# A change to a kernel

A Trainium2 kernel in Tile for eight cores. Each change is traced through the code before it is run; then its result is given, and at the end why.

## The inputs

From the reference program:

~~~python
D_MODEL = 1024
BATCH = 1
SEQ = 2048
DEPTH = 1
M_HEADS = 4
M_DH = D_MODEL // 8
M_W = M_HEADS * M_DH
M_CHUNK = 64
CONV_K = 4
F_HEADS = 8
F_DH = D_MODEL // 16
F_W = F_HEADS * F_DH
Q_BLOCK = 128
D_MIX = M_W + F_W
EPS = 1e-6
SPLITS = (M_W, M_W, M_W, M_W, M_W, M_HEADS, M_HEADS,
          F_W, F_W, F_W, F_W, F_HEADS)
SPLIT_IDX = [int(s) for s in np.cumsum(SPLITS)[:-1]]
D_IN = int(sum(SPLITS))
kernel_name = "hymba_mlstm_fox_adaln_layer"
_drawn_inputs = setup_float32
def setup_float32(seed: int = 0) -> dict:
    key = jax.random.key(0)
    ks = jax.random.split(key, 16)
    f32 = jnp.float32
    x = jax.random.normal(ks[0], (BATCH, SEQ, D_MODEL), f32)
    c = jax.random.normal(ks[1], (BATCH, D_MODEL), f32)
    norm_g = 1.0 + 0.02 * jax.random.normal(ks[2], (DEPTH, D_MODEL), f32)
    w_ada = 0.5 * D_MODEL ** -0.5 * jax.random.normal(ks[3], (DEPTH, D_MODEL, 3 * D_MODEL), f32)
    b_ada = 0.02 * jax.random.normal(ks[4], (DEPTH, 3 * D_MODEL), f32)
    w_in = D_MODEL ** -0.5 * jax.random.normal(ks[5], (DEPTH, D_MODEL, D_IN), f32)
    conv_w = CONV_K ** -0.5 * jax.random.normal(ks[6], (DEPTH, CONV_K, 2 * M_W), f32)
    conv_b = 0.01 * jax.random.normal(ks[7], (DEPTH, 2 * M_W), f32)
    b_igate = 0.1 * jax.random.normal(ks[8], (DEPTH, M_HEADS), f32)
    b_fgate_m = (jnp.linspace(3.0, 6.0, M_HEADS, dtype=f32)[None, :]
                 + 0.1 * jax.random.normal(ks[9], (DEPTH, M_HEADS), f32))
    mlstm_norm_g = 1.0 + 0.02 * jax.random.normal(ks[10], (DEPTH, M_W), f32)
    b_fgate_f = (jnp.linspace(1.0, 5.0, F_HEADS, dtype=f32)[None, :]
                 + 0.1 * jax.random.normal(ks[11], (DEPTH, F_HEADS), f32))
    fox_qnorm_g = 1.0 + 0.02 * jax.random.normal(ks[12], (DEPTH, F_DH), f32)
    fox_knorm_g = 1.0 + 0.02 * jax.random.normal(ks[13], (DEPTH, F_DH), f32)
    w_out = D_MIX ** -0.5 * jax.random.normal(ks[14], (DEPTH, D_MIX, D_MODEL), f32)
    return {"x": x, "c": c, "norm_g": norm_g, "w_ada": w_ada, "b_ada": b_ada,
            "w_in": w_in, "conv_w": conv_w, "conv_b": conv_b, "b_igate": b_igate,
            "b_fgate_m": b_fgate_m, "mlstm_norm_g": mlstm_norm_g, "b_fgate_f": b_fgate_f,
            "fox_qnorm_g": fox_qnorm_g, "fox_knorm_g": fox_knorm_g, "w_out": w_out}
def setup_float32(seed=0):
    import zlib
    import numpy as np
    out = dict(_drawn_inputs(seed))
    spreads = {}
    factors = {'norm_g': 6.396,
     'b_ada': 2.937,
     'conv_b': 64.0,
     'b_igate': 64.0,
     'mlstm_norm_g': 29.023,
     'fox_qnorm_g': 8.0,
     'fox_knorm_g': 8.0}
    for name, (base, spread) in spreads.items():
        noise = np.random.default_rng([zlib.crc32(name.encode()), seed]).standard_normal(out[name].shape)
        drawn = base * np.exp(spread * noise) if base else spread * noise
        out[name] = __import__('jax').numpy.asarray(drawn.astype(out[name].dtype))
    for name, factor in factors.items():
        out[name] = (out[name] * factor).astype(out[name].dtype)
    return out
def setup_inputs():
    return {k: jnp.asarray(v).astype(jnp.bfloat16) for k, v in setup_float32(0).items()}
~~~

## The kernel

This version passes the check below.

~~~python
import math
import concourse.bass as bass
from concourse import mybir
ACT = mybir.ActivationFunctionType
ALU = mybir.AluOpType
AX = mybir.AxisListType
BF = mybir.dt.bfloat16
F32 = mybir.dt.float32
P = 128
PAD = 4
GROUPS = [list(range(8))]
NEG = -1.0e30
EPS = 1e-6
LNS = math.log(1.0 / math.sqrt(128.0))
def input_shard_spec():
    ax = ("core_a", "core_b", "hbm")
    return {"w_ada": (None, None, ax), "b_ada": (None, ax)}
def kernel(tc, ins, outs):
    nc = tc.nc
    out = outs[0]
    pid = nc.partition_id()
    par = pid % 2
    hd = pid // 2
    V, S, G, T = nc.vector, nc.scalar, nc.gpsimd, nc.tensor
    from contextlib import ExitStack
    with ExitStack() as es:
        sb = es.enter_context(tc.sbuf_pool(name="sb", bufs=1))
        big = es.enter_context(tc.sbuf_pool(name="big", bufs=1))
        w1 = es.enter_context(tc.sbuf_pool(name="w1", bufs=1))
        xhp = es.enter_context(tc.sbuf_pool(name="xhp", bufs=2))
        q2p = es.enter_context(tc.sbuf_pool(name="q2p", bufs=16))
        wk = es.enter_context(tc.sbuf_pool(name="wk", bufs=2))
        ps = es.enter_context(tc.psum_pool(name="ps", bufs=2))
        ps1 = es.enter_context(tc.psum_pool(name="ps1", bufs=1))
        def mm_tile(name="mm"):
            return ps.tile([P, 512], F32, tag="mm", name=name)
        def s_tile(dt=F32, name="S"):
            return ps.tile([P, 2048 if dt == BF else 1024], dt, tag="S", name=name)
        def tp_tile(dt, name="tp"):
            return ps1.tile([P, 1024 if dt == BF else 512], dt, tag="tp", name=name)
        dinfo = mybir.DependencyInfo(mybir.DependencyClass.Sync, mybir.DependencyReason.DATA)
        rows = sb.tile([32, P], BF, name="rows")
        crows = sb.tile([16, P], BF, name="crows")
        wa = w1.tile([P, 8, 384], BF, tag="wa", name="wa")
        xo = w1.tile([P, 2, 1024], BF, tag="A", name="xo")
        wf = w1.tile([P, 8, 266], BF, tag="wf", name="wf")
        wm = sb.tile([P, 8, 384], BF, name="wm")
        wqk = sb.tile([P, 8, 256], BF, name="wqk")
        wo = sb.tile([P, 8, 512], BF, name="wo")
        hraw = big.tile([P, 2, 8, 1024], BF, tag="big", name="hraw")
        hown = sb.tile([P, 8, 1024], BF, name="hown")
        gq = sb.tile([P, 64], BF, name="gq")
        gk = sb.tile([P, 64], BF, name="gk")
        gm_ = sb.tile([P, P], BF, name="gm_")
        gbb = sb.tile([P, 3], BF, name="gbb")
        gb = sb.tile([P, 3], F32, name="gb")
        xs = sb.tile([P, 4, 512], BF, name="xs")
        win = ins["w_in"][0].rearrange("(k p) c -> p k c", p=P)
        for h in range(2):
            nc.sync.dma_start(out=xo[:, h, :], in_=ins["x"][0, bass.ds(pid * 128 + 1024 * h, 128), :])
        nc.scalar.dma_start(out=rows[0:8, :], in_=ins["c"][0].rearrange("(k p) -> k p", p=P))
        nc.sync.dma_start(out=wa[:], in_=ins["w_ada"][0].rearrange("(k p) c -> p k c", p=P))
        nc.scalar.dma_start(out=rows[8:16, :], in_=ins["norm_g"][0].rearrange("(k p) -> k p", p=P))
        nc.scalar.dma_start(out=rows[16:19, :], in_=ins["b_ada"][0].rearrange("(k p) -> k p", p=P))
        for s in range(4):
            nc.sync.dma_start(out=wf[:, :, 64 * s:64 * s + 64], in_=win[:, :, bass.ds(pid * 64 + 2568 + 512 * s, 64)])
        nc.sync.dma_start(out=wf[:, :, 256:257], in_=win[:, :, bass.ds(pid + 4616, 1)])
        nc.sync.dma_start(out=wf[:, :, 257:265], in_=win[:, :, 2560:2568])
        nc.sync.dma_start(out=gq[:], in_=ins["fox_qnorm_g"][0:1, :].broadcast_to([P, 64]))
        nc.sync.dma_start(out=gk[:], in_=ins["fox_knorm_g"][0:1, :].broadcast_to([P, 64]))
        for q in range(2):
            nc.sync.dma_start(out=crows[4 * q:4 * q + 4, :], in_=ins["conv_w"][0, :, bass.ds(hd * 128 + 512 * q, 128)])
            nc.sync.dma_start(out=crows[8 + q:9 + q, :], in_=ins["conv_b"][0:1, bass.ds(hd * 128 + 512 * q, 128)])
        nc.sync.dma_start(out=gbb[:, 0:1], in_=ins["b_fgate_f"][0:1, bass.ds(pid, 1)].broadcast_to([P, 1]))
        nc.sync.dma_start(out=gbb[:, 1:2], in_=ins["b_igate"][0:1, bass.ds(hd, 1)].broadcast_to([P, 1]))
        nc.sync.dma_start(out=gbb[:, 2:3], in_=ins["b_fgate_m"][0:1, bass.ds(hd, 1)].broadcast_to([P, 1]))
        def after(dep):
            def ld(o, i):
                d = nc.sync.dma_start(out=o, in_=i)
                tc.add_manual_dep(d.ins, dep.ins.name, dinfo, reason="load after the exchange")
            return ld
        def late_loads(dep):
            ld = after(dep)
            for s in range(2):
                ld(wqk[:, :, 128 * s:128 * s + 128], win[:, :, bass.ds(hd * 128 + 512 * s, 128)])
            ld(hown[:], hraw[:, bass.ds(par, 1)].rearrange("p o r t -> p (o r) t"))
            for s, o in enumerate((1024, 1536, 2048)):
                ld(wm[:, :, 128 * s:128 * s + 128], win[:, :, bass.ds(hd * 128 + o, 128)])
            ld(gm_[:], ins["mlstm_norm_g"][0:1, bass.ds(hd * 128, 128)].broadcast_to([P, P]))
            ld(wo[:], ins["w_out"][0].rearrange("(k p) c -> p k c", p=P)[:, :, bass.ds(par * 512, 512)])
            for j in range(4):
                ld(xs[:, j, :], ins["x"][0, bass.ds(hd * 128 + 512 * j, 128), bass.ds(par * 512, 512)])
        idf = sb.tile([P, P], F32, name="idf")
        idb = sb.tile([P, P], BF, name="idb")
        maskS = sb.tile([P, P], BF, name="maskS")
        maskT = sb.tile([P, P], BF, name="maskT")
        maskL = sb.tile([P, P], F32, name="maskL")
        tri = sb.tile([P, P], F32, name="tri")
        ones = sb.tile([P, P], F32, name="ones")
        mhalf = sb.tile([P, 32], F32, name="mhalf")
        sel = sb.tile([8, 8, P], F32, name="sel")
        tab = sb.tile([P, 2], F32, name="tab")
        flag = sb.tile([P, 1], F32, name="flag")
        V.memset(ones[:], 1.0)
        V.memset(idf[:], 0.0)
        G.affine_select(out=idf[:], in_=idf[:], compare_op=ALU.not_equal, fill=1.0, base=0,
                        pattern=[[-1, P]], channel_multiplier=1)
        def more_constants():
            V.memset(maskS[:], 0.0)
            G.affine_select(out=maskS[:], in_=maskS[:], compare_op=ALU.is_ge, fill=NEG, base=0,
                            pattern=[[-1, P]], channel_multiplier=1)
            V.memset(maskT[:], 0.0)
            G.affine_select(out=maskT[:], in_=maskT[:], compare_op=ALU.is_ge, fill=NEG, base=0,
                            pattern=[[1, P]], channel_multiplier=-1)
            V.memset(maskL[:], LNS)
            G.affine_select(out=maskL[:], in_=maskL[:], compare_op=ALU.is_ge, fill=NEG, base=0,
                            pattern=[[1, P]], channel_multiplier=-1)
            G.affine_select(out=tri[:], in_=ones[:], compare_op=ALU.is_ge, fill=0.0, base=0,
                            pattern=[[1, P]], channel_multiplier=-1)
            V.memset(sel[:], 0.0)
            late(G.affine_select(out=sel[:], in_=sel[:], compare_op=ALU.not_equal, fill=1.0, base=0,
                            pattern=[[-1, 8], [0, P]], channel_multiplier=1), pows[1])
        ss = sb.tile([P, 2], F32, name="ss")
        rr = sb.tile([P, 2], F32, name="rr")
        xT = w1.tile([P, 2, 1024], BF, tag="xT", name="xT")
        xhs = {}
        pows = []
        def late(d, dep):
            tc.add_manual_dep(d.ins, dep.ins.name, dinfo, reason="not before it is needed")
            return d
        def prep_a(h):
            junk = wk.tile([P, 1024], BF, tag="junk", name="junk")
            S.activation(junk[:], xo[:, h, :], ACT.Square, accum_out=ss[:, h:h + 1])
        def prep_b(h):
            V.tensor_scalar(rr[:, h:h + 1], ss[:, h:h + 1], 1.0 / 1024, EPS, ALU.mult, ALU.add)
            pows.append(G.tensor_tensor(rr[:, h:h + 1], rr[:, h:h + 1], mhalf[:, 0:1], ALU.pow))
            xhs[h] = xhp.tile([P, 1024], BF, tag="xh", name="xh")
            V.tensor_scalar(xhs[h][:], xo[:, h, :], rr[:, h:h + 1], None, ALU.mult)
        def prep_c(h):
            tp = s_tile(BF, "tpx")
            for k in range(8):
                T.transpose(tp[:, k * P:(k + 1) * P], xhs[h][:, k * P:(k + 1) * P], idb[:])
            return tp
        def prep_d(h, tp):
            V.tensor_copy(xT[:, h, 0:512], tp[:, 0:512])
            S.copy(xT[:, h, 512:1024], tp[:, 512:1024])
            with tc.collective(replica_groups=GROUPS, shared_outs=[hraw[:, h]], sems=1, stream="fo"[h]) as cc:
                nx = cc.remote_dma_broadcast_einops(hraw[:, h], xT[:, h], remote_sem=cc.sems[0],
                                                    repeat="R p f -> S p R f")
                last = cc.last_trigger
                cc.wait_inc(cc.sems[0], nx, acquire=[hraw[:, h]])
            return last
        cols = sb.tile([P, 19], F32, name="cols")
        modl = sb.tile([P, 3], F32, name="modl")
        moda = sb.tile([P, 8, 3], F32, name="moda")
        mod = moda[:].rearrange("p r c -> p (r c)")
        cT = sb.tile([P, 8], BF, name="cT")
        av = sb.tile([P, 8], F32, name="av")
        ug = sb.tile([P, 16, 10], F32, name="ug")
        us = {}
        shb = sb.tile([P, 8, 2], BF, name="shb")
        wfs = w1.tile([P, 8, 266], BF, tag="wfs", name="wfs")
        Bf = sb.tile([P, 265], F32, name="Bf")
        bp = mm_tile("bp")
        def bias_rows(c0, w, n, dst, na=2):
            for k in range(8):
                for a in range(na):
                    T.matmul(dst[:, 0:n], shb[:, k, a:a + 1].broadcast_to([P, P]), w[:, k, c0:c0 + n],
                             start=(k == 0 and a == 0), stop=(k == 7 and a == na - 1))
        with tc.manual_schedule(engines={mybir.EngineType.PE, mybir.EngineType.Activation, mybir.EngineType.DVE}):
            V.tensor_copy(idb[:], idf[:])
            tp = tp_tile(BF)
            T.transpose(tp[:, 0:8], rows[0:8, :], idb[0:8, 0:8])
            V.tensor_copy(cT[:], tp[:, 0:8])
            V.memset(mhalf[:], -0.5)
            V.memset(tab[:, 0:1], 0.0)
            V.memset(tab[:, 1:2], 1.0)
            prep_a(0)
            prep_a(1)
            prep_b(0)
            t0 = prep_c(0)
            prep_d(0, t0)
            mp = mm_tile()
            for ct in range(3):
                for k in range(8):
                    T.matmul(mp[:, ct:ct + 1], wa[:, k, ct * P:(ct + 1) * P], cT[:, k:k + 1],
                             start=(k == 0), stop=(k == 7))
            tp = tp_tile(BF)
            T.transpose(tp[:, 0:19], rows[0:19, :], idb[0:19, 0:19])
            V.tensor_copy(cols[:], tp[:, 0:19])
            V.tensor_add(modl[:], mp[:, 0:3], cols[:, 16:19])
            with tc.collective(replica_groups=GROUPS, shared_outs=[moda[:]], sems=1, stream="m") as cc:
                nm_ = cc.remote_dma_broadcast_einops(moda[:], modl[:], remote_sem=cc.sems[0], repeat="R p f -> S p R f")
                cc.wait_inc(cc.sems[0], nm_, acquire=[moda[:]])
            prep_b(1)
            t1 = prep_c(1)
            late_loads(prep_d(1, t1))
            V.tensor_copy(flag[:], tab[:, bass.ds(par, 1)])
            V.tensor_copy(shb[:, :, 0], mod[:, 0:8])
            V.tensor_tensor(shb[:, :, 1], mod[:, 0:8], shb[:, :, 0], ALU.subtract)
            V.scalar_tensor_tensor(av[:], mod[:, 8:16], 1.0, cols[:, 8:16], ALU.add, ALU.mult)
            bias_rows(0, wf, 265, bp)
            for k in range(8):
                if k % 3 < 2:
                    V.tensor_scalar(wfs[:, k, 0:265], wf[:, k, 0:265], av[:, k:k + 1], None, ALU.mult)
                else:
                    S.activation(wfs[:, k, 0:265], wf[:, k, 0:265], ACT.Copy, scale=av[:, k:k + 1])
            bfc = S.copy(Bf[:], bp[:, 0:265])
        more_constants()
        gqk = sb.tile([P, 64], F32, name="gqk")
        qa = sb.tile([P, 16, P], BF, name="qa")
        ka = w1.tile([P, 16, P], BF, tag="B", name="ka")
        late(G.memset(qa[:], 0.0), pows[1])
        late(G.memset(ka[:], 0.0), pows[1])
        G.memset(qa[:, :, 64:67], 1.0)
        G.memset(ka[:, :, 67:68], 1.0)
        va = sb.tile([P, 16, 72], BF, name="va")
        sz = sb.tile([P, 16, 64], F32, name="sz")
        late(V.tensor_copy(gb[:], gbb[:]), bfc)
        late(V.scalar_tensor_tensor(gqk[:], gq[:], 0.125, gk[:], ALU.mult, ALU.mult), bfc)
        def fox_group(gi):
            u = us.pop(gi)
            g4 = slice(gi * 4, gi * 4 + 4)
            G.tensor_copy(ug[:, g4, 0:9], u[:, :, 256:265])
            sq = w1.tile([P, 4, P], F32, tag="Dm", name="sq")
            S.activation(sq[:], u[:, :, 0:128], ACT.Square)
            rs = wk.tile([P, 8], F32, tag="rs", name="rs")
            V.tensor_reduce(rs[:], sq[:].rearrange("p r (a d) -> p (r a) d", a=2), AX.X, ALU.add)
            V.tensor_scalar(rs[:], rs[:], 1.0 / 64, EPS, ALU.mult, ALU.add)
            G.tensor_tensor(rs[:], rs[:], mhalf[:, 0:8], ALU.pow)
            G.tensor_copy(va[:, g4, 0:64], u[:, :, 128:192])
            tz = wk.tile([P, 4, 64], F32, tag="tz", name="tz")
            S.activation(tz[:], u[:, :, 192:256], ACT.Tanh, scale=0.5)
            V.scalar_tensor_tensor(sz[:, g4, :], tz[:], 1.0, u[:, :, 192:256], ALU.add, ALU.mult)
            kg = w1.tile([P, 4, 64], F32, tag="kg", name="kg")
            G.tensor_tensor(kg[:], u[:, :, 64:128], gqk[:].unsqueeze(1).broadcast_to([P, 4, 64]), ALU.mult)
            rsv = rs[:].rearrange("p (r a) -> p r a", a=2)
            V.tensor_tensor(qa[:, g4, 0:64], u[:, :, 0:64], rsv[:, :, 0:1].broadcast_to([P, 4, 64]), ALU.mult)
            V.tensor_tensor(ka[:, g4, 0:64], kg[:], rsv[:, :, 1:2].broadcast_to([P, 4, 64]), ALU.mult)
        kT = sb.tile([P, 2048], BF, name="kT")
        q1 = sb.tile([P, 2048], BF, name="q1")
        def aug_transpose(dst, src, g2):
            tp_ = s_tile(BF, "tpa")
            for r in range(8):
                T.transpose(tp_[:, r * P:(r + 1) * P], src[:, g2 * 8 + r, :], idb[:])
            S.copy(dst[:, g2 * 1024:(g2 + 1) * 1024], tp_[:, 0:1024])
        V.memset(va[:, :, 64:65], 2.0)
        gt = sb.tile([P, 3, 16], F32, name="gt")
        ex = sb.tile([P, 2, 17], F32, name="ex")
        V.memset(ex[:], 0.0)
        cum = sb.tile([P, 2, 16], F32, name="cum")
        nf = sb.tile([P, 16], F32, name="nf")
        nf2 = sb.tile([P, 16], F32, name="nf2")
        def gates():
            for c, o in enumerate((slice(0, 1), bass.ds(hd + 1, 1), bass.ds(hd + 5, 1))):
                V.tensor_scalar(gt[:, c, :], ug[:, :, o].rearrange("p r o -> p (r o)"), gb[:, c:c + 1], None, ALU.add)
            gf = gt[:, 0:3:2, :]
            ab = sb.tile([P, 2, 16], F32, name="ab")
            V.scalar_tensor_tensor(ab[:], gf, -1.0, gf, ALU.mult, ALU.max)
            S.activation(ab[:], ab[:], ACT.Exp, scale=-1.0)
            S.activation(ab[:], ab[:], ACT.Ln, bias=1.0)
            S.activation(tab[:, 0:1], tab[:, 0:1], ACT.Tanh)
            lf = sb.tile([P, 2, 16], F32, name="lf")
            V.scalar_tensor_tensor(lf[:], gf, 0.0, ab[:], ALU.min, ALU.subtract)
            cp = tp_tile(F32)
            T.matmul(cp[:, 0:32], tri[:], lf[:].rearrange("p a b -> p (a b)"), start=True, stop=True)
            T.matmul(cp[:, 32:64], ones[:], lf[:].rearrange("p a b -> p (a b)"), start=True, stop=True)
            tot = sb.tile([P, 64], F32, name="tot")
            V.tensor_copy(tot[:], cp[:, 0:64])
            for a in range(2):
                V.tensor_tensor_scan(ex[:, a, 1:17], ones[:, 0:16], tot[:, 32 + 16 * a:48 + 16 * a], 0.0, ALU.mult, ALU.add)
            V.tensor_add(cum[:], tot[:, 0:32].rearrange("p (a b) -> p a b", a=2), ex[:, :, 0:16])
            V.tensor_scalar(nf[:], cum[:, 0, :], -1.0, None, ALU.mult)
            V.tensor_copy(ka[:, :, 64], nf[:])
            V.tensor_tensor(nf2[:], nf[:], ka[:, :, 64], ALU.subtract)
            V.tensor_copy(ka[:, :, 65], nf2[:])
            V.tensor_tensor(ka[:, :, 66], nf2[:], ka[:, :, 65], ALU.subtract)
            for g2 in range(2):
                aug_transpose(kT, ka, g2)
        def fox_pair(rt):
            pa = s_tile()
            for a in range(2):
                for k in range(8):
                    T.matmul(pa[:, a * 512:a * 512 + 265], hraw[:, (rt + a) // 8, (rt + a) % 8, k * P:(k + 1) * P],
                             wfs[:, k, 0:265], start=(k == 0), stop=(k == 7))
            if rt // 4 not in us:
                us[rt // 4] = wk.tile([P, 4, 266], F32, tag="u", name="u")
            V.tensor_tensor(us[rt // 4][:, rt % 4:rt % 4 + 2, 0:265],
                            pa[:].rearrange("p (a b) -> p a b", a=2)[:, :, 0:265],
                            Bf[:].unsqueeze(1).broadcast_to([P, 2, 265]), ALU.add)
        qkT = [None, None]
        bq = sb.tile([P, 2], F32, name="bq")
        bqf = sb.tile([P, 2], F32, name="bqf")
        Bm = sb.tile([P, 384], F32, name="Bm")
        bhl = sb.tile([2, 256], BF, name="bhl")
        bl2 = sb.tile([2, 2, 256], BF, name="bl2")
        ones2 = sb.tile([2, P], BF, name="ones2")
        def qk_fold():
            bp = mm_tile("bp")
            for q in range(2):
                for k in range(8):
                    T.matmul(bp[:, 2 * q:2 * q + 2], wqk[:, k, q * P:(q + 1) * P], shb[:, k, :],
                             start=(k == 0), stop=(k == 7))
            V.tensor_reduce(bq[:], bp[:, 0:4].rearrange("p (a b) -> p a b", a=2), AX.X, ALU.add)
            V.tensor_scalar(bqf[:], bq[:], flag[:], None, ALU.mult)
            for k in range(8):
                S.activation(wqk[:, k, :], wqk[:, k, :], ACT.Copy, scale=av[:, k:k + 1])
        def wm_fold():
            bp = mm_tile("bp")
            bias_rows(0, wm, 384, bp, 1)
            V.tensor_copy(Bm[:], bp[:, 0:384])
            V.memset(ones2[:], 1.0)
            V.tensor_copy(bhl[:], Bm[0:2, 128:384])
            V.tensor_tensor(bl2[:, 0, :], Bm[0:2, 128:384], bhl[:], ALU.subtract)
            V.tensor_scalar(bl2[:, 1, :], bl2[:, 0, :], idf[0:2, 1:2], None, ALU.mult)
            V.scalar_tensor_tensor(bl2[:, 0, :], bhl[:], idf[0:2, 0:1], bl2[:, 1, :], ALU.mult, ALU.add)
            V.tensor_copy(bl2[:, 1, :], bl2[:, 0, :])
            for k in range(8):
                if k % 2:
                    V.tensor_scalar(wm[:, k, :], wm[:, k, :], av[:, k:k + 1], None, ALU.mult)
                else:
                    S.activation(wm[:, k, :], wm[:, k, :], ACT.Copy, scale=av[:, k:k + 1])
        for rt in range(0, 16, 2):
            fox_pair(rt)
            if rt % 4 == 2:
                fox_group(rt // 4)
            if rt == 10:
                qk_fold()
            if rt == 12:
                wm_fold()
        tp = tp_tile(BF)
        late(T.transpose(tp[:, 0:10], crows[0:10, :], idb[0:10, 0:10]), bfc)
        wh = sb.tile([P, 10], F32, name="wh")
        V.tensor_copy(wh[:, 0:8], tp[:, 0:8])
        V.tensor_scalar(wh[:, 8:10], tp[:, 8:10], 0.5, None, ALU.mult)
        dg = sb.tile([P, 8, P], BF, name="dg")
        with tc.high_priority():
            gates()
        aug_transpose(q1, qa, 0)
        aug_transpose(q1, qa, 1)
        to = sb.tile([P, 8, P], F32, name="to")
        vm = sb.tile([P, 8, 132], BF, name="vm")
        gz = w1.tile([P, 8, P], F32, tag="wa", name="gz")
        gmh = sb.tile([P, P], F32, name="gmh")
        kn_ = sb.tile([P, 8, P], BF, name="kn_")
        V.memset(vm[:, :, 128:129], 1.0)
        uTs = [None, None]
        def own(r, k):
            return hown[:, r, k * P:(k + 1) * P]
        def qk_proj(q):
            if uTs[0] is None:
                uTs[0] = w1.tile([P, 2, PAD + 1024], BF, tag="A", name="uT")
            uT = uTs[0][:, q, :]
            pa = mm_tile()
            for k in range(8):
                T.matmul(pa[:, 0:PAD], wqk[:, k, q * P:(q + 1) * P], hraw[:, 0, 7, k * P + P - PAD:(k + 1) * P],
                         start=(k == 0), stop=(k == 7))
            S.activation(uT[:, 0:PAD], pa[:, 0:PAD], ACT.Identity, scale=flag[:], bias=bqf[:, q:q + 1])
            pa = s_tile()
            for h4 in range(2):
                for k in range(8):
                    T.matmul(pa[:, h4 * 512:h4 * 512 + 512], wqk[:, k, q * P:(q + 1) * P],
                             hown[:, h4 * 4:h4 * 4 + 4, k * P:(k + 1) * P], start=(k == 0), stop=(k == 7))
            for h4 in range(2):
                S.activation(uT[:, PAD + h4 * 512:PAD + (h4 + 1) * 512], pa[:, h4 * 512:h4 * 512 + 512], ACT.Identity,
                             bias=bq[:, q:q + 1])
        def qk_conv(q):
            uT = uTs[0][:, q, :]
            qk_ = sb.tile([P, 1024], BF, name=f"qk{q}")
            for h in range(2):
                pc = mm_tile()
                for t in range(4):
                    b0 = PAD - 3 + t + h * 512
                    T.matmul(pc[:], dg[:, 4 * q + t, :], uT[:, b0:b0 + 512], start=(t == 0), stop=(t == 3))
                sv = wk.tile([P, 512], F32, tag="junk", name="sv")
                S.activation(sv[:], pc[:], ACT.Identity, scale=0.5, bias=wh[:, 8 + q:9 + q])
                th = xhp.tile([P, 512], F32, tag="xh", name="th")
                S.activation(th[:], pc[:], ACT.Tanh, scale=0.5, bias=wh[:, 8 + q:9 + q])
                V.scalar_tensor_tensor(qk_[:, h * 512:(h + 1) * 512], th[:], 1.0, sv[:], ALU.add, ALU.mult)
            qkT[q] = qk_
        def v_proj():
            pa = s_tile()
            for r in range(8):
                for k in range(8):
                    T.matmul(pa[:, r * P:(r + 1) * P], own(r, k), wm[:, k, 0:P], start=(k == 0), stop=(k == 7))
            V.tensor_tensor(vm[:, :, 0:P], pa[:].rearrange("p (a b) -> p a b", a=8),
                            Bm[:, 0:P].unsqueeze(1).broadcast_to([P, 8, P]), ALU.add)
        def oz_proj(r4):
            pa = s_tile()
            for b in range(2):
                T.matmul(pa[:, b * 512:b * 512 + 512], ones2[:], bl2[:].rearrange("p a b -> p (a b)"), start=True, stop=False)
                for a in range(2):
                    c0 = b * 512 + a * 256
                    for k in range(8):
                        T.matmul(pa[:, c0:c0 + 256], own(r4 * 4 + b * 2 + a, k), wm[:, k, P:384],
                                 start=False, stop=(a == 1 and k == 7))
            pv_ = pa[:].rearrange("p (a b) -> p a b", a=4)
            rs_ = slice(r4 * 4, r4 * 4 + 4)
            tz = w1.tile([P, 4, P], F32, tag="Dm", name="tzm")
            S.activation(tz[:], pv_[:, :, P:256], ACT.Tanh, scale=0.5)
            S.activation(to[:, rs_, :], pv_[:, :, 0:P], ACT.Tanh, scale=0.5)
            S.activation(to[:, rs_, :], to[:, rs_, :], ACT.Identity, bias=1.0)
            V.scalar_tensor_tensor(gz[:, rs_, :], tz[:], 1.0, pv_[:, :, P:256], ALU.add, ALU.mult)
            G.tensor_tensor(gz[:, rs_, :], gz[:, rs_, :], gmh[:].unsqueeze(1).broadcast_to([P, 4, P]), ALU.mult)
        V.tensor_scalar(gmh[:], gm_[:], 0.5, None, ALU.mult)
        ymr = [sb.tile([P, 8, P], BF, name=f"ymr{z}") for z in range(2)]
        ym = [sb.tile([P, 8, P], BF, name=f"ym{z}") for z in range(2)]
        dn = sb.tile([P, 8], F32, name="dn")
        mv = sb.tile([P, 8, 2], F32, name="mv")
        hs = w1.tile([P, 8, P], F32, tag="wf", name="hs")
        Wt = w1.tile([P, 8, P], F32, tag="wfs", name="Wt")
        nms = w1.tile([P, 8, 132], F32, tag="B", name="nms")
        C = sb.tile([P, 129], F32, name="C")
        def end_state():
            tp = tp_tile(BF)
            for j in range(8):
                T.transpose(tp[:, j * P:(j + 1) * P], qkT[1][:, j * P:(j + 1) * P], idb[:])
            V.tensor_copy(kn_[:], tp[:].rearrange("p (a b) -> p a b", a=8))
            ce = mm_tile()
            for j in range(8):
                vw = wk.tile([P, 132], BF, tag="vw", name="vw")
                G.tensor_tensor(vw[:, 0:129], vm[:, j, 0:129], we[:, j:j + 1].broadcast_to([P, 129]), ALU.mult)
                T.matmul(ce[:, 0:129], kn_[:, j, :], vw[:, 0:129], start=(j == 0), stop=(j == 7))
            ceb = sb.tile([P, 130], BF, name="ceb")
            V.memset(ceb[:, 129:130], 0.0)
            V.tensor_copy(ceb[:, 0:129], ce[:, 0:129])
            cea = sb.tile([P, 8, 130], BF, name="cea")
            with tc.collective(replica_groups=GROUPS, shared_outs=[cea[:]], sems=1, stream="m") as cc:
                n0 = cc.remote_dma_broadcast_einops(cea[:], ceb[:], remote_sem=cc.sems[0], repeat="R p f -> S p R f")
                trig = cc.last_trigger
                cc.wait_inc(cc.sems[0], n0, acquire=[cea[:]])
            return cea, trig
        def mlstm_prep():
            for h4 in range(2):
                mb = mm_tile()
                for jj in range(4):
                    T.matmul(mb[:, jj * P:(jj + 1) * P], sel[:, h4 * 4 + jj, :], Mrow[:], start=True, stop=True)
                Dm = w1.tile([P, 4, P], F32, tag="Dm", name="Dm")
                V.tensor_tensor(Dm[:], maskL[:].unsqueeze(1).broadcast_to([P, 4, P]),
                                mb[:].rearrange("p (a b) -> p a b", a=4), ALU.subtract)
                for jj in range(4):
                    j = h4 * 4 + jj
                    S.activation(Wt[:, j, :], Dm[:, jj, :], ACT.Exp, bias=gO[:, j:j + 1])
        vws = sb.tile([P, 7, 132], BF, name="vws")
        sts = w1.tile([P, 8, P], BF, tag="A", name="sts")
        cbs = sb.tile([P, 8, 132], BF, name="cbs")
        cus = w1.tile([P, 7, 129], F32, tag="xT", name="cus")
        def mlstm_early():
            qT, kmT = qkT
            G.tensor_tensor(vws[:, :, 0:129], vm[:, 0:7, 0:129], wsj[:, 0:7].unsqueeze(2).broadcast_to([P, 7, 129]),
                            ALU.mult)
            cu = s_tile()
            for j in range(6):
                c0 = (j // 3) * 512 + (j % 3) * 129
                T.matmul(cu[:, c0:c0 + 129], kn_[:, j, :], vws[:, j, 0:129], start=True, stop=True)
            S.copy(cus[:, 0:6, :].rearrange("p (a b) c -> p a (b c)", a=2),
                   cu[:].rearrange("p (a b) -> p a b", a=2)[:, :, 0:387])
            cu = mm_tile()
            T.matmul(cu[:, 0:129], kn_[:, 6, :], vws[:, 6, 0:129], start=True, stop=True)
            S.copy(cus[:, 6, :], cu[:, 0:129])
            for j4 in range(2):
                sp = mm_tile()
                for jj in range(4):
                    cs = slice((j4 * 4 + jj) * P, (j4 * 4 + jj + 1) * P)
                    T.matmul(sp[:, jj * P:(jj + 1) * P], kmT[:, cs], qT[:, cs], start=True, stop=True)
                s4 = slice(j4 * 4, j4 * 4 + 4)
                V.tensor_tensor(sts[:, s4, :], Wt[:, s4, :], sp[:].rearrange("p (a b) -> p a b", a=4), ALU.mult)
        def mlstm_states(cea):
            V.tensor_scalar(C[:], cea[:, bass.ds(hd * 2, 1), 0:129].rearrange("p a b -> p (a b)"), flag[:], None, ALU.mult)
            V.tensor_copy(cbs[:, 0, 0:129], C[:])
            for j in range(7):
                V.scalar_tensor_tensor(C[:], C[:], dec[:, j:j + 1], cus[:, j, :], ALU.mult, ALU.add)
                V.tensor_copy(cbs[:, j + 1, 0:129], C[:])
        def mlstm():
            qT, kmT = qkT
            for j in range(8):
                cs = slice(j * P, (j + 1) * P)
                nm = mm_tile()
                T.matmul(nm[:, 132:261], qT[:, cs], cbs[:, j, 0:129], start=True, stop=True)
                T.matmul(nm[:, 0:129], sts[:, j, :], vm[:, j, 0:129], start=True, stop=True)
                S.copy(nms[:, j, 0:129], nm[:, 0:129])
                V.scalar_tensor_tensor(nms[:, j, 0:129], nm[:, 132:261], wint[:, j:j + 1], nms[:, j, 0:129],
                                       ALU.mult, ALU.add)
                G.tensor_tensor(hs[:, j, :], to[:, j, :], nms[:, j, 0:128], ALU.mult)
                bs = wk.tile([P, 6], F32, tag="bs", name="bs")
                V.bn_stats(bs[:], hs[:, j, :])
                V.bn_aggr(mv[:, j, :], bs[:])
                if j % 4 == 3:
                    z = j // 4
                    c4 = slice(z * 4, z * 4 + 4)
                    V.scalar_tensor_tensor(dn[:, c4], nms[:, c4, 128], -1.0, em[:, c4], ALU.mult, ALU.max)
                    V.tensor_tensor(dn[:, c4], dn[:, c4], nms[:, c4, 128], ALU.max)
                    rc = sb.tile([P, 4], F32, name=f"rc{z}")
                    V.reciprocal(rc[:], dn[:, c4])
                    V.tensor_scalar(rc[:], rc[:], 0.5, None, ALU.mult)
                    vv = sb.tile([P, 4], F32, name=f"vv{z}")
                    V.tensor_tensor(vv[:], mv[:, c4, 1], rc[:], ALU.mult)
                    V.tensor_tensor(vv[:], vv[:], rc[:], ALU.mult)
                    V.tensor_scalar(vv[:], vv[:], EPS, None, ALU.add)
                    G.tensor_tensor(vv[:], vv[:], mhalf[:, 0:4], ALU.pow)
                    for jj in range(4):
                        jz = z * 4 + jj
                        V.scalar_tensor_tensor(hs[:, jz, :], hs[:, jz, :], mv[:, jz, 0:1], gz[:, jz, :],
                                               ALU.subtract, ALU.mult)
                    V.tensor_tensor(vv[:], vv[:], rc[:], ALU.mult)
                    for jj in range(4):
                        jz = z * 4 + jj
                        G.tensor_tensor(ym[z][:, 2 * jj:2 * jj + 2, :],
                                        hs[:, jz, :].unsqueeze(1).broadcast_to([P, 2, P]),
                                        vv[:, jj:jj + 1].unsqueeze(2).broadcast_to([P, 2, P]), ALU.mult)
                    with tc.collective(replica_groups=GROUPS, shared_outs=[ymr[z][:]], sems=1, stream="m") as cc:
                        n0 = cc.remote_dma_broadcast_einops(ymr[z][:], ym[z][:], remote_sem=cc.sems[0],
                                                            rearrange="R p S f -> S p R f")
                        cc.wait_inc(cc.sems[0], n0, acquire=[ymr[z][:]])
        yf = [sb.tile([P, 8, 64], BF, name=f"yf{p}") for p in range(4)]
        yfr = [sb.tile([P, 8, 64], BF, name=f"yfr{p}") for p in range(4)]
        q2s = {}
        obrs = []
        def do_max(i):
            n = (i + 1) * P
            npair = 1 if n <= 1024 else 2
            res = qa[:, i, 67:68]
            if i == 0:
                sp_ = s_tile()
                T.matmul(sp_[:, 0:P], q1[:, 0:P], kT[:, 0:P], start=True, stop=False)
                T.matmul(sp_[:, 0:P], idb[:], maskS[:], start=False, stop=True)
                V.tensor_reduce(res, sp_[:, 0:P], AX.X, ALU.max, negate=True)
                return
            w = n // (2 * npair)
            mx = wk.tile([P, 2], F32, tag="mx", name="mx")
            for pr in range(npair):
                sp_ = s_tile()
                for h in range(2):
                    c0 = (2 * pr + h) * w
                    last = c0 + w == n
                    T.matmul(sp_[:, h * 512:h * 512 + w], q1[:, i * P:(i + 1) * P], kT[:, c0:c0 + w],
                             start=True, stop=not last)
                    if last:
                        T.matmul(sp_[:, h * 512 + w - P:h * 512 + w], idb[:], maskS[:], start=False, stop=True)
                V.tensor_reduce(res if npair == 1 else mx[:, pr:pr + 1],
                                sp_[:].rearrange("p (a b) -> p a b", a=2)[:, :, 0:w], AX.XY, ALU.max,
                                negate=(npair == 1))
            if npair == 2:
                V.tensor_reduce(res, mx[:], AX.X, ALU.max, negate=True)
        def do_q2(i):
            tq = tp_tile(BF)
            T.transpose(tq[:, 0:P], qa[:, i, :], idb[:])
            q2 = q2p.tile([P, P], BF, tag="q2", name="q2")
            S.copy(q2[:], tq[:, 0:P])
            q2s[i] = q2
        pend = []
        def flush():
            while pend:
                pend.pop(0)()
        def do_att(i):
            q2 = q2s.pop(i)
            nb = i + 1
            ngr = (nb + 7) // 8
            edges = [nb * g // ngr for g in range(ngr + 1)]
            o_box = []
            for g in range(ngr):
                lo, hi = edges[g], edges[g + 1]
                st_ = s_tile()
                for jj in range(hi - lo):
                    j = lo + jj
                    T.matmul(st_[:, jj * P:(jj + 1) * P], kT[:, j * P:(j + 1) * P], q2[:],
                             start=True, stop=(j != i))
                    if j == i:
                        T.matmul(st_[:, jj * P:(jj + 1) * P], idb[:], maskT[:], start=False, stop=True)
                pt = wk.tile([P, 1024], BF, tag="pt", name="pt")
                S.activation(pt[:, 0:(hi - lo) * P], st_[:, 0:(hi - lo) * P], ACT.Exp)
                flush()
                def pv(lo=lo, hi=hi, pt=pt):
                    if lo == 0:
                        o_box.append(ps1.tile([P, 512], F32, tag="O", name="O"))
                    o_ = o_box[0]
                    for j in range(lo, hi):
                        T.matmul(o_[:, 0:65], pt[:, (j - lo) * P:(j - lo + 1) * P], va[:, j, 0:65],
                                 start=(j == 0), stop=(j == i))
                    if hi == nb:
                        rd = wk.tile([P, 1], F32, tag="rd", name="rd")
                        V.reciprocal(rd[:], o_[:, 64:65])
                        t = i % 4
                        V.scalar_tensor_tensor(yf[i // 4][:, 2 * t:2 * t + 2, :],
                                               o_[:, 0:64].unsqueeze(1).broadcast_to([P, 2, 64]), rd[:],
                                               sz[:, i, :].unsqueeze(1).broadcast_to([P, 2, 64]), ALU.mult, ALU.mult)
                pend.append(pv)
        def exchange(q):
            with tc.collective(replica_groups=GROUPS, shared_outs=[yfr[q][:]], sems=1, stream="f") as cc:
                n0 = cc.remote_dma_broadcast_einops(yfr[q][:], yf[q][:], remote_sem=cc.sems[0],
                                                    rearrange="R p S f -> S p R f")
                cc.wait_inc(cc.sems[0], n0, acquire=[yfr[q][:]])
        yT2 = w1.tile([P, 2, 8, P], BF, tag="xT", name="yT2")
        yTs = [yT2[:, 0], yT2[:, 1]]
        def finish_a(q):
            tp_ = tp_tile(BF)
            yT = yTs[q % 2]
            for h in range(4):
                T.transpose(tp_[:, h * P:(h + 1) * P], ymr[q % 2][:, 2 * h + q // 2, :], idb[:])
            V.tensor_copy(yT[:, 0:4, :], tp_[:, 0:512].rearrange("p (a b) -> p a b", a=4))
        def finish(q):
            tp_ = tp_tile(BF)
            yT = yTs[q % 2]
            for h in range(4):
                T.transpose(tp_[:, h * P:(h + 1) * P], yfr[q][:, 2 * h:2 * h + 2, :].rearrange("p a b -> p (a b)"),
                            idb[:])
            po = mm_tile()
            for k in range(4):
                T.matmul(po[:], yT[:, k, :], wo[:, k, :], start=(k == 0), stop=False)
            V.tensor_copy(yT[:, 4:8, :], tp_[:, 0:512].rearrange("p (a b) -> p a b", a=4))
            for k in range(4, 8):
                T.matmul(po[:], yT[:, k, :], wo[:, k, :], start=False, stop=(k == 7))
            ob = sb.tile([P, 512], BF, name=f"ob{q}")
            V.tensor_tensor(ob[:], xs[:, q, :], po[:], ALU.add)
            if q == 0:
                obrs.append(big.tile([P, 4, 8, 512], BF, tag="big", name="obr"))
            obr = obrs[0][:, q]
            with tc.collective(replica_groups=GROUPS, shared_outs=[obr], sems=1, stream="o") as cc:
                n0 = cc.remote_dma_broadcast_einops(obr, ob[:], remote_sem=cc.sems[0], repeat="R p f -> S p R f")
                cc.wait_inc(cc.sems[0], n0, acquire=[obr])
            nc.sync.dma_start(out=out[0, q * 512:(q + 1) * 512, :].rearrange("(t p) (h d) -> p t h d", p=P, h=2),
                              in_=obr.rearrange("p (t h) d -> p t h d", h=2))
        for c in range(8):
            V.tensor_scalar(dg[:, c, :], idb[:], wh[:, c:c + 1], None, ALU.mult)
        qk_proj(1)
        v_proj()
        qk_conv(1)
        with tc.high_priority():
            B_, I_ = cum[:, 1, :], gt[:, 1, :]
            gmn = sb.tile([P, 16], F32, name="gmn")
            V.tensor_tensor(gmn[:], I_, B_, ALU.subtract)
            tp = tp_tile(F32)
            T.transpose(tp[0:16, 0:P], gmn[:], idf[:])
            sc0 = sb.tile([16, P], F32, name="sc0")
            grow = sb.tile([16, P], F32, name="grow")
            V.tensor_copy(grow[:], tp[0:16, 0:P])
            V.tensor_tensor_scan(sc0[:], grow[:], grow[:], 0.0, ALU.max, ALU.max)
            tp = tp_tile(F32)
            T.transpose(tp[0:1, 0:16], sc0[:, P - 1:P], idf[0:16, 0:16])
            prow = sb.tile([1, 17], F32, name="prow")
            tmx = sb.tile([1, 16], F32, name="tmx")
            V.memset(prow[:], 0.0)
            V.tensor_copy(tmx[:], tp[0:1, 0:16])
            V.tensor_tensor_scan(prow[:, 1:17], tmx[:], tmx[:], 0.0, ALU.max, ALU.max)
            tp = tp_tile(F32)
            T.matmul(tp[:, 0:17], ones[0:1, :], prow[:], start=True, stop=True)
            T.transpose(tp[0:16, 32:33], prow[:, 0:16], idf[0:1, 0:1])
            pre = sb.tile([P, 17], F32, name="pre")
            V.tensor_copy(pre[:], tp[:, 0:17])
            V.tensor_scalar(sc0[:], sc0[:], tp[0:16, 32:33], None, ALU.max)
            tp = tp_tile(F32)
            T.transpose(tp[:, 0:16], sc0[:], idf[0:16, 0:16])
            Mn = sb.tile([P, 16], F32, name="Mn")
            V.tensor_copy(Mn[:], tp[:, 0:16])
            ownt = sb.tile([P, 3, 8], F32, name="ownt")
            preO = sb.tile([P, 9], F32, name="preO")
            V.tensor_copy(ownt[:, 0, :], gmn[:, bass.ds(par * 8, 8)])
            V.tensor_copy(ownt[:, 1, :], Mn[:, bass.ds(par * 8, 8)])
            V.tensor_copy(ownt[:, 2, :], cum[:, 1, bass.ds(par * 8, 8)])
            V.tensor_copy(preO[:], pre[:, bass.ds(par * 8, 9)])
            gO, MO, BO = ownt[:, 0, :], ownt[:, 1, :], ownt[:, 2, :]
            em = sb.tile([P, 8], F32, name="em")
            V.tensor_tensor(em[:], BO, MO, ALU.add)
            V.tensor_scalar(em[:], em[:], -1.0, 80.0, ALU.mult, ALU.min)
            S.activation(em[:], em[:], ACT.Exp)
            we = sb.tile([P, 8], F32, name="we")
            V.tensor_scalar(we[:], gO, preO[:, 8:9], None, ALU.subtract)
            S.activation(we[:], we[:], ACT.Exp)
            wsj = sb.tile([P, 8], F32, name="wsj")
            V.tensor_tensor(wsj[:], gO, preO[:, 1:9], ALU.subtract)
            S.activation(wsj[:], wsj[:], ACT.Exp)
            dec = sb.tile([P, 8], F32, name="dec")
            V.tensor_tensor(dec[:], preO[:, 0:8], preO[:, 1:9], ALU.subtract)
            S.activation(dec[:], dec[:], ACT.Exp)
            wint = sb.tile([P, 8], F32, name="wint")
            V.tensor_tensor(wint[:], preO[:, 0:8], MO, ALU.subtract)
            V.tensor_scalar(wint[:], wint[:], LNS, None, ALU.add)
            gdone = S.activation(wint[:], wint[:], ACT.Exp)
            tp = tp_tile(F32)
            T.transpose(tp[0:8, 0:P], MO, idf[:])
            Mrow = sb.tile([8, P], F32, name="Mrow")
            V.tensor_copy(Mrow[:], tp[0:8, 0:P])
            cea, trig = end_state()
        gbc = sb.tile([P, 512], F32, name="gbc")
        gsel = sb.tile([P, 4], F32, name="gsel")
        V.tensor_copy(gsel[:], mod[:, bass.ds(par * 4 + 16, 4)])
        gp = mm_tile()
        for c in range(4):
            T.matmul(gp[:, c * P:(c + 1) * P], gsel[:, c:c + 1].broadcast_to([P, P]), idf[:], start=True, stop=True)
        S.copy(gbc[:], gp[:])
        for k in range(8):
            d = G.tensor_tensor(wo[:, k, :], wo[:, k, :], gbc[:], ALU.mult)
            tc.add_manual_dep(d.ins, trig.ins.name, dinfo, reason="not before it is needed")
        qk_proj(0)
        for i in range(3):
            do_max(i)
        qk_conv(0)
        for i in range(3, 6):
            do_max(i)
        mlstm_prep()
        oz_proj(0)
        mlstm_early()
        for i in range(6, 8):
            do_max(i)
        mlstm_states(cea)
        for i in range(8):
            do_q2(i)
        oz_proj(1)
        do_max(8)
        mlstm()
        for i in range(16):
            if i < 7:
                do_max(9 + i)
                if i == 0:
                    do_q2(8)
                do_q2(9 + i)
            do_att(i)
            if i % 4 == 3:
                flush()
                exchange(i // 4)
            if i in (6, 10, 13):
                q = {6: 0, 10: 1, 13: 2}[i]
                finish_a(q)
                finish(q)
            if i == 14:
                finish_a(3)
        finish(3)
~~~

## The check

Each version is built for the chip and then run in the instruction-level simulator with its race detector on. The run must end, and the outputs must be finite and agree with the reference within bounds. A version can fail by a data race, a semaphore race, a deadlock, NaN or inf, wrong values, a read of memory that it has not written, or a refusal by the build. The simulator fills memory that was never written with NaN and refuses most reads of bytes that still belong to an earlier tile. Tile gives a tile its slot at its first write; tiles of one tag take their slots in the order in which the code first writes them, while other ready work may be reordered; a deadlock over slots is found when the kernel is built. The race detector takes semaphore waits and drains, with what follows from them, as order. Queue order serves between TensorE's matmuls and transposes, except in the row-tile case below; on another engine it does not order a compute instruction's write after an earlier compute instruction's read, whatever the distance. It also counts as data races, when nothing orders them, two engines on one PSUM bank and 32-partition quadrant, reads included; two matmuls from different row tiles of one tiling mode into one bank and quadrant; and two Pool instructions in which different Q7 cores both read or both write the same 16 partitions, the cores being counted from each operand's start partition. A wait on an engine's compute instruction covers its earlier compute instructions. Most reads of SBUF or PSUM bytes last written under another tensor's name are refused, padding included.

## Change 1, to the kernel above

~~~diff
--- before.py
+++ after.py
@@ -240,11 +240,13 @@
         kT = sb.tile([P, 2048], BF, name="kT")
         q1 = sb.tile([P, 2048], BF, name="q1")
         def aug_transpose(dst, src, g2):
-            tp_ = s_tile(BF, "tpa")
+            tp_ = ps.tile([P, 1024], BF, tag="mm", name="tpa")
             for r in range(8):
                 T.transpose(tp_[:, r * P:(r + 1) * P], src[:, g2 * 8 + r, :], idb[:])
-            S.copy(dst[:, g2 * 1024:(g2 + 1) * 1024], tp_[:, 0:1024])
-        V.memset(va[:, :, 64:65], 2.0)
+            if g2:
+                V.tensor_copy(dst[:, 1024:2048], tp_[:])
+            else:
+                S.copy(dst[:, 0:1024], tp_[:])
         gt = sb.tile([P, 3, 16], F32, name="gt")
         ex = sb.tile([P, 2, 17], F32, name="ex")
         V.memset(ex[:], 0.0)
@@ -275,8 +277,6 @@
             V.tensor_tensor(nf2[:], nf[:], ka[:, :, 64], ALU.subtract)
             V.tensor_copy(ka[:, :, 65], nf2[:])
             V.tensor_tensor(ka[:, :, 66], nf2[:], ka[:, :, 65], ALU.subtract)
-            for g2 in range(2):
-                aug_transpose(kT, ka, g2)
         def fox_pair(rt):
             pa = s_tile()
             for a in range(2):
@@ -326,8 +326,6 @@
                 fox_group(rt // 4)
             if rt == 10:
                 qk_fold()
-            if rt == 12:
-                wm_fold()
         tp = tp_tile(BF)
         late(T.transpose(tp[:, 0:10], crows[0:10, :], idb[0:10, 0:10]), bfc)
         wh = sb.tile([P, 10], F32, name="wh")
@@ -336,8 +334,6 @@
         dg = sb.tile([P, 8, P], BF, name="dg")
         with tc.high_priority():
             gates()
-        aug_transpose(q1, qa, 0)
-        aug_transpose(q1, qa, 1)
         to = sb.tile([P, 8, P], F32, name="to")
         vm = sb.tile([P, 8, 132], BF, name="vm")
         gz = w1.tile([P, 8, P], F32, tag="wa", name="gz")
@@ -623,8 +619,15 @@
         for c in range(8):
             V.tensor_scalar(dg[:, c, :], idb[:], wh[:, c:c + 1], None, ALU.mult)
         qk_proj(1)
+        wm_fold()
         v_proj()
+        with tc.high_priority():
+            aug_transpose(kT, ka, 0)
+            aug_transpose(kT, ka, 1)
         qk_conv(1)
+        oz_proj(0)
+        aug_transpose(q1, qa, 0)
+        aug_transpose(q1, qa, 1)
         with tc.high_priority():
             B_, I_ = cum[:, 1, :], gt[:, 1, :]
             gmn = sb.tile([P, 16], F32, name="gmn")
@@ -681,6 +684,15 @@
             Mrow = sb.tile([8, P], F32, name="Mrow")
             V.tensor_copy(Mrow[:], tp[0:8, 0:P])
             cea, trig = end_state()
+        for i in range(3):
+            do_max(i)
+        qk_proj(0)
+        for i in range(3, 5):
+            do_max(i)
+        oz_proj(1)
+        qk_conv(0)
+        mlstm_prep()
+        mlstm_early()
         gbc = sb.tile([P, 512], F32, name="gbc")
         gsel = sb.tile([P, 4], F32, name="gsel")
         V.tensor_copy(gsel[:], mod[:, bass.ds(par * 4 + 16, 4)])
@@ -691,28 +703,17 @@
         for k in range(8):
             d = G.tensor_tensor(wo[:, k, :], wo[:, k, :], gbc[:], ALU.mult)
             tc.add_manual_dep(d.ins, trig.ins.name, dinfo, reason="not before it is needed")
-        qk_proj(0)
-        for i in range(3):
+        mlstm_states(cea)
+        for i in range(5, 8):
             do_max(i)
-        qk_conv(0)
-        for i in range(3, 6):
-            do_max(i)
-        mlstm_prep()
-        oz_proj(0)
-        mlstm_early()
-        for i in range(6, 8):
-            do_max(i)
-        mlstm_states(cea)
-        for i in range(8):
+        for i in range(9):
             do_q2(i)
-        oz_proj(1)
-        do_max(8)
+            if i == 3:
+                do_max(8)
         mlstm()
         for i in range(16):
             if i < 7:
                 do_max(9 + i)
-                if i == 0:
-                    do_q2(8)
                 do_q2(9 + i)
             do_att(i)
             if i % 4 == 3:
~~~

### Trace

1. Hunks in diff order.
 - 1: `aug_transpose` takes its PSUM tile from tag "mm" instead of "S", and half 1 is evacuated by `V.tensor_copy`. The line `V.memset(va[:, :, 64:65], 2.0)` is deleted.
 - 2: both `aug_transpose(kT, ka, g2)` calls leave `gates`.
 - 3: `wm_fold()` leaves the `fox_pair` loop.
 - 4: the two `q1` transposes leave their place after `gates()`.
 - 5: `wm_fold` is placed before `v_proj`; the `kT` transposes follow it at high priority; `oz_proj(0)` and the `q1` transposes follow `qk_conv(1)`.
 - 6: `do_max(0..4)`, `qk_proj(0)`, `oz_proj(1)`, `qk_conv(0)`, `mlstm_prep` and `mlstm_early` are placed after the gate section.
 - 7: the old sequence is removed; `mlstm_states`, `do_max(5..7)`, nine `do_q2` calls and `do_max(8)` are arranged anew, and `do_q2(8)` leaves the last loop.

2. Tile of `aug_transpose`. `ps.tile([P, 1024], BF, tag="mm")` is 1024 × 2 = 2048 bytes, one bank, the same as the [P, 512] F32 "mm" tiles. PSUM stays at mm 2 + S 4 + tp 1 + O 1 = 8 banks. Eight 128-column bf16 transposes at byte offsets 0, 256, …, 1792 fill it exactly. Each has unit step, even length and a start on a 4-byte boundary, which the Trainium skill's PSUM page gives as the form where every element lands at its own address.
 `V.tensor_copy(dst[:, 1024:2048], tp_[:])` is 1024 bf16 columns from PSUM into SBUF; a VectorE read of any dtype from PSUM is legal there. Shapes agree on both branches.

3. The deleted memset. Who else writes `va[:, :, 64]`? The tile is `va = sb.tile([P, 16, 72], BF, name="va")`. Its remaining writer is in `fox_group`: `G.tensor_copy(va[:, g4, 0:64], u[:, :, 128:192])`. For gi = 0 that is rows 0..3, columns 0..63; for gi = 1 rows 4..7; for gi = 3 rows 12..15, again columns 0..63. Columns 64..71 get nothing.
 The nearby memsets `G.memset(qa[:, :, 64:67], 1.0)` and `G.memset(ka[:, :, 67:68], 1.0)` name other tiles, and `V.memset(vm[:, :, 128:129], 1.0)` is the mLSTM value tile. No added line in any hunk writes `va`.

4. Is column 64 read? In `do_att`, `pv` issues `T.matmul(o_[:, 0:65], pt[...], va[:, j, 0:65], start=(j == 0), stop=(j == i))`. The moving operand spans columns 0..64, so column 64 is included. At i = 0, j = 0 it reads `va[:, 0, 64]` on all 128 partitions; at i = 7 it reads rows 0..7; at i = 15 rows 0..15. The other consumer is `V.reciprocal(rd[:], o_[:, 64:65])`: this column holds the softmax denominator (2.0 times the sum, paired with the tanh-form gate that lacks a factor of one half).
 So the first `pv`, run by `flush()` during i = 1, reads bytes that nothing has written. `va` sits in pool `sb` with bufs=1 under its own name, so no earlier tile supplied a value. The fill is NaN; from there `o_[:, 64]`, `rd`, `yf[0]`, and after the exchange every output block would be NaN. This is met on every schedule and every core.

5. `wm_fold` moved. `v_proj` reads `wm` and `Bm`; both are written by `wm_fold()`, which stands immediately before it. `oz_proj(0)` reads `bl2` and `ones2`, also written there. `late_loads` fills `wm` earlier. The order in code is write then read, and Tile tracks it.

6. `kT` and `q1`. `ka` columns 64..66 are written in `gates`, traced before the moved transposes. `ka` shares tag "B" with `nms`, first written in `mlstm`, after the transposes. `qa` column 67 is written by `do_max(i)`; the `q1` transposes come before `do_max(0)`, as in the passing code, so column 67 still holds the 0.0 from `G.memset(qa[:], 0.0)`. Closed by that line and the tracked write-after-read.

7. Tags in w1. "A": `xo`, then `uT`, then `sts`. `qk_conv(0)`, the last reader of `uT`, precedes `mlstm_early`, which writes `sts` first. "Dm": `sq`, then `tzm` from `oz_proj(0)` and `oz_proj(1)`, then `Dm` twice in `mlstm_prep`; each is read before the next tile's first write. "xT": `xT`, `cus`, then `yT2` at `finish_a(0)`. "wa": `wa`, then `gz` in `oz_proj(0)`; `gmh` is set from `gm_` before the calls. No cycle appears here.

8. Names used after the moves. `mlstm_prep` needs `Mrow` and `gO`, set in the gate section above it; `mlstm_early` needs `wsj`, `kn_` and `qkT[0]`. `kn_` comes from `end_state`, `qkT[0]` from `qk_conv(0)` two lines earlier. `mlstm_states(cea)` follows `mlstm_early`, which writes `cus`.

9. `do_q2` keys. `range(9)` makes 0..8, and `do_max(8)` runs at i == 3, before `do_q2(8)` at i = 8. The last loop adds 9..15 for i = 0..6, so 16 keys in total against bufs=16. `do_att(i)` pops key i, which exists each time.

10. High priority on the `kT` transposes. They take "mm" slots after those of `qk_proj(1)` and `wm_fold` in code order; those tiles are freed by `S.activation`, `V.tensor_reduce` or `V.tensor_copy` that do not depend on `kT`. No wait loops back from what is printed.

11. Weighing. The reordering holds up in steps 5 to 10. The loss of the memset leaves `va[:, :, 64]` never written, and the first PV matmul reads it unconditionally. The root is a read of never-written memory; NaN in the outputs would be its consequence, and ranks second. The forecast is failure by that read.

Verdict before the run: it reads memory that it has not written, or goes out of bounds (chance of passing: 2 in 100).

### Result

The version read memory that it had not written, or went out of bounds.

~~~text
concourse.bass_interp.WorkerFailure: Worker process crashed during simulation: 1 (exit code 1), 2 (exit code 1), 3 (exit code 1), 4 (exit code 1), 5 (exit code 1), 6 (exit code 1), 7 (exit code 1), 8 (exit code 1)
Worker 1 raised RuntimeError: Attempt to read data for sbuf tensor va_344 (id: 52) accessed memory that's partially uninitialized
(The other workers' errors are in this exception's `raised`, and on stderr.)
~~~

## Trying a fix

Steps 3 and 4 of the trace found this fault. The message's sbuf tensor va_344 is the tile `va`, and "partially uninitialized" fits columns 0..63 written by `fox_group` and column 64 by nothing once `V.memset(va[:, :, 64:65], 2.0)` is deleted. The repair has to supply that 2.0 before any PV matmul.

~~~diff
--- before.py
+++ after.py
@@ -248,4 +248,5 @@
             else:
                 S.copy(dst[:, 0:1024], tp_[:])
+        V.memset(va[:, :, 64:65], 2.0)
         gt = sb.tile([P, 3, 16], F32, name="gt")
         ex = sb.tile([P, 2, 17], F32, name="ex")
~~~

The restored memset writes column 64 of all 16 rows on all 128 partitions, the only column up to 64 that lacked a writer, so `va[:, j, 0:65]` is whole and the denominator is again twice the sum. It adds no tile and no space. The risk is a fault of the reordering that the first one hid: a slot cycle among the "mm", "S" or w1 tags, or a race in the moved parts. Steps 5 to 10 found none, which outweighs it. Chance of passing: 85 in 100.

The patched version passed the check.

The pass confirms that the missing 2.0 in column 64 was the fault and that the rest of the change runs with it; the version was not run on a chip. The patch cures the fault. It gives up only the deletion of the memset and keeps the reordering. The line could as well stand right after `va = sb.tile([P, 16, 72], BF, name="va")`. No hunk of the reordering was tested alone.

## Why change 1 failed

The check refuses most reads of memory that was never written, this matmul's among them; that way to fail is stated with the check. Before the change, the deleted memset protected the 65-column operand of the PV matmul. Its 2.0 also matches `sz`, built as (tanh + 1) times z without a half.

A chip would be harmed too, by the code: the divisor would be formed from whatever SBUF bytes lay in column 64, so `yf` would be wrong, and with it every output block, since `finish` sums the attention and mLSTM products into one `po`. Not run on a chip.

The trace in hindsight. Step 3 decided it, by listing the writers of `va`; step 4 followed the column to the matmul and the reciprocal. The recounts hold: 64 written columns against 65 read, a 1024 × 2 = 2048-byte tile, 2 + 4 + 1 + 1 = 8 banks, and 9 + 7 = 16 keys of `do_q2`. In step 10 one detail slips: `V.tensor_reduce` frees the "mm" tile of `qk_fold`, while those of `qk_proj(1)` and `wm_fold` are freed by `S.activation` and `V.tensor_copy`. The pass of the patched version, which differs from the failing one by the memset alone, settles for the simulator what steps 2 and 5 to 10 expected: the "mm" tile, the moved `wm_fold`, the w1 tags and the high-priority `kT` transposes.

To carry over. When a change deletes a write to part of a tile, list the writes to that tile that still come before each read, and compare the ranges that they cover with the range that the read takes.
